# A change to a kernel

A Trainium2 kernel in Tile for eight cores. Each change is traced through the code before it is run; then its result is given, and at the end why.

## The inputs

From the reference program:

~~~python
D_MODEL = 2048
BATCH = 1
SEQ = 256
DEPTH = 1
PLE_DIM = 256
CHUNK = 128
SGU_GROUPS = 8
SGU_GROUP_DIM = 128
SGU_WIDTH = SGU_GROUPS * SGU_GROUP_DIM
SB_HEADS = 8
SB_HEAD_DIM = 128
SB_WIDTH = SB_HEADS * SB_HEAD_DIM
Q_BLOCK = 128
FFN_HIDDEN = ((8 * D_MODEL + 3 * 256 - 1) // (3 * 256)) * 256
EPS = 1e-6
IN_COLS = 2 * SGU_WIDTH + 3 * SB_WIDTH + 2 * D_MODEL
N_MEM = 256
D_MIX = D_MODEL
D_CONV = 3 * D_MIX // 8
D_POOL = 3 * D_MIX // 8
D_XATT = D_MIX // 4
CONV_HEAD_DIM = 128
CONV_HEADS = D_CONV // CONV_HEAD_DIM
CONV_WIDTH = 3
POOL_WINDOWS = (2, 4, 8, 16)
POOL_GROUPS = len(POOL_WINDOWS)
POOL_GROUP_DIM = D_POOL // POOL_GROUPS
XATT_HEADS = 4
XATT_HEAD_DIM = D_XATT // XATT_HEADS
D_FF = ((8 * D_MODEL // 3 + 255) // 256) * 256
FFN_CONV_WIDTH = 3
D_IN = 3 * D_CONV + D_POOL + D_XATT
_drawn_inputs = setup_float32
def setup_float32(seed=0):
    out = dict(first_inputs(seed))
    for name, value in second_inputs(seed + 1).items():
        if name != "x":
            out[name + "_2"] = value
    return out
def setup_float32(seed=0):
    import zlib
    import numpy as np
    out = dict(_drawn_inputs(seed))
    spreads = {}
    factors = {'sgu_norm_g': 4.246,
     'q_norm_g': 6.023,
     'k_norm_g': 6.213,
     'ple_norm_g': 6.022,
     'g_mem_2': 8.0,
     'pool_scale_2': 8.798,
     'ffn_conv_b_2': 26.861,
     'g_ffn_2': 5.13}
    for name, (base, spread) in spreads.items():
        noise = np.random.default_rng([zlib.crc32(name.encode()), seed]).standard_normal(out[name].shape)
        drawn = base * np.exp(spread * noise) if base else spread * noise
        out[name] = __import__('jax').numpy.asarray(drawn.astype(out[name].dtype))
    for name, factor in factors.items():
        out[name] = (out[name] * factor).astype(out[name].dtype)
    return out
def setup_inputs():
    return {k: jnp.asarray(v).astype(jnp.bfloat16) for k, v in setup_float32(0).items()}
~~~

## The kernel

This version passes the check below. Parts that the changes do not touch are left out, as marked.

~~~python
from concourse import mybir
import concourse.bass as bass
import numpy as np
import ml_dtypes
AF = mybir.ActivationFunctionType
ALU = mybir.AluOpType
AX = mybir.AxisListType
BF = mybir.dt.bfloat16
F32 = mybir.dt.float32
CORES = ("core_a", "core_b", "hbm")
EPS = 1e-6
T = 128
HID = 704
SHARED = (
    ("f1", 6, ('ut', 'us', 'c1', 'c0', 'pt_', 'pT', 'xc', 'th', 'om', 'ee', 't0', 'x5', 'm4', 'qn')),
    ("f2", 5, ('plwa', 'plwb', 'ev', 'cc', 'sg', 'zc')),
    ("h5", 11, ('ym', 'qb', 'um', 'wt', 'wT', 'sq', 'qT', 'pb', 'pbT', 'mg', 'jk', 'jf', 'gvt', 'fo', 'dg', 'cv', 'Y', 'M', 'xg')),
)
def input_shard_spec():
    c = CORES
    return {
        "sgu_norm_g": (None, c, None),
        "w_s": (None, c, None, None),
        "b_s": (None, c, None),
        "w_up_a": (None, None, c),
        "w_up_b": (None, None, c),
        "w_o": (None, None, c),
        "ffn_norm_g": (None, c),
        "w_ffn_out": (None, c, None),
        "ple_norm_g": (None, c),
        "w_ple_gate": (None, None, c),
        "w_ple": (None, None, c),
        "g_mix_2": (None, c),
        "conv_w_2": (None, None, c),
        "w_out_2": (None, None, c),
        "g_ffn_2": (None, c),
        "w_down_2": (None, None, c),
        "g_final_2": (c,),
    }
def _bands():
    out = np.zeros((4, 128, 3, 128), np.float32)
    s = np.arange(128)[:, None]
    t = np.arange(128)[None, :]
    for g, k in enumerate((2, 4, 8, 16)):
        inside = (s <= t) & (s > t - k)
        out[g, :, 0, :] = inside / np.minimum(t + 1.0, k) - (s == t)
        out[g, :, 1, :] = inside / float(k) - (s == t)
        out[g, :, 2, :] = (s - 128 > t - k) / float(k)
    return out.reshape(4, 128, 384)
def kernel(tc, ins, outs):
    nc = tc.nc
    out = outs[0]
    V, S, G, P = nc.vector, nc.scalar, nc.gpsimd, nc.tensor
    groups = [list(range(8))]
# ... lines 55 to 60 left out
    with ExitStack() as es:
# ... lines 62 to 64 left out
        def sb(shape, dt=BF, name=None, tag=None, bufs=None):
            kw = {}
            for sh, n, names in SHARED:
                if name in names:
                    tag, bufs = sh, n
            if tag:
                kw["tag"] = tag
            if bufs:
                kw["bufs"] = bufs
            return pool.tile(shape, dt, name=name, **kw)
        def mmps(shape, dt=F32, name="mm"):
            return pp.tile(shape, dt, name=name, tag="mm", bufs=4)
        def tpps(shape, dt=F32, name="tp"):
            return pp.tile(shape, dt, name=name, tag="tp", bufs=2)
        def smps(shape, dt=F32, name="sm"):
            return pp.tile(shape, dt, name=name, tag="sm", bufs=2)
        stream = []
        ahead_ns = [3300]
        def wdma(o, i):
            d = nc.sync.dma_start(out=o, in_=i)
            n = 1
            for v in o.shape:
                n *= v
            run = i.shape[-1] * 2
            ns = n * 2 / 330.0 * (2 if run < 512 else 1)
            ahead = ns
            for prev, pns in reversed(stream):
                if ahead > ahead_ns[0]:
                    tc.add_manual_dep(
                        d.ins, prev.ins.name,
                        mybir.DependencyInfo(mybir.DependencyClass.Sync, mybir.DependencyReason.DATA),
                        reason="bounded weight stream",
                    )
                    break
                ahead += pns
            stream.append((d, ns))
            return d
        x_d = ins["x"][0]
        cst = sb([128, 384], name="cst")
        nc.sync.dma_start(out=cst[:], in_=consts_d[:])
        identb, upper = cst[:, 0:128], cst[:, 128:256]
        arow = sb([16, 128], name="arow")
        nc.scalar.dma_start(out=arow[:], in_=ins["attn_norm_g"][0].rearrange("(k p) -> k p", p=128))
        xt = sb([128, 2, 2048], name="xt", tag="xm")
        for h in range(2):
            wdma(xt[:, h, :], x_d[h * 128:(h + 1) * 128, :])
        pid = nc.sync.partition_id()
        gpid = nc.gpsimd.partition_id()
        R2 = sb([128, 22528], name="R2")
        gb = [sb([128, 2, 8, 256], name=f"G{i}") for i in range(3)]
        stats = {nm: sb([128, 2, 8], F32, name="St" + nm) for nm in ("x1", "x2", "x3", "x4", "fin")}
        cc = es.enter_context(tc.collective(
            replica_groups=groups, sems=32,
            shared_outs=[t[:] for t in gb] + [R2[:, 0:12288]] + [t[:] for t in stats.values()]))
        sems = iter(cc.sems)
        prowA = sb([32, 128], name="prowA")
        V.memset(prowA[:], 0.0)
        prowB = sb([80, 128], name="prowB")
        V.memset(prowB[:], 0.0)
        def prow_dma(tile, r0, n, src):
            return G.dma_start(out=tile[r0:r0 + n, 0:src.shape[-1]], in_=src)
        prow_dma(prowA, 8, 1, ins["q_norm_g"][:, :])
        prow_dma(prowA, 9, 1, ins["k_norm_g"][:, :])
        prow_dma(prowA, 10, 1, ins["sgu_norm_g"][0])
        ws_raw = sb([128, 128], name="ws_raw")
        G.dma_start(out=ws_raw[:], in_=ins["w_s"][0, 0])
        bs_bc = sb([128, 128], name="bs_bc")
        for i, nm in enumerate(("ffn_norm_g", "ple_norm_g", "g_mix_2", "g_ffn_2")):
            prow_dma(prowA, 2 * i, 2, ins[nm][0].rearrange("(k p) -> k p", p=128))
        G.dma_start(out=bs_bc[:], in_=ins["b_s"][0, 0:1, :].to_broadcast([128, 128]))
        R0 = sb([128, 22528], name="R0", tag="R0")
        wq = R0[:, 0:16 * 512].rearrange("p (k n) -> p k n", k=16)
        wu = R0[:, 8192:8192 + 2048].rearrange("p (k n) -> p k n", k=16)
# ... lines 138 to 157 left out
        for k0 in range(0, 16, 8):
            wdma(wo[:, k0:k0 + 8], ins["w_o"][0].rearrange("(k p) n -> p k n", p=128)[:, k0:k0 + 8])
        def load_ffn_in(w, src, chunks=slice(0, 5), step=4):
            r = src.rearrange("(k p) n -> p k n", p=128)
            for c0, cn, o, half in ((0, 384, 0, 0), (0, 384, 768, 1), (384, 320, 384, 0), (640, 64, 704, 1),
                                    (384, 256, 1152, 1))[chunks]:
                kn = 16 if cn < 128 else step
                for k0 in range(0, 16, kn):
                    wdma(w[:, k0:k0 + kn, o:o + cn],
                         r[:, k0:k0 + kn, bass.ds(pid * HID + half * 5632 + c0, cn)])
        def load_ffn_out(w, src):
            r = src[0:640].rearrange("(k p) n -> p k n", p=128)
            for k0 in range(5):
                wdma(w[:, k0], r[:, k0])
            wdma(w[0:64, 5], src[640:704])
        wfi = R2[:].rearrange("p (k n) -> p k n", k=16)
        ahead_ns[0] = 1300
        load_ffn_in(wfi, ins["w_ffn_in"][0], step=2)
        ones_f = sb([128, 128], F32, name="ones_f")
        V.memset(ones_f[:], 1.0)
        ones_b = sb([128, 1], name="ones_b")
        V.memset(ones_b[:], 1.0)
        mhalf = sb([128, 4], F32, name="mhalf")
        V.memset(mhalf[:], -0.5)
        identf = sb([128, 128], F32, name="identf")
        V.tensor_copy(identf[:], identb)
        masked = cst[:, 256:384]
        ga_ps = smps([128, 16], BF)
        P.transpose(ga_ps[:], arow[:], cst[0:16, 0:16])
        ga_col = sb([128, 16], F32, name="ga_col")
        V.tensor_copy(ga_col[:], ga_ps[:])
        means = []
        def rms_pow(dst, ss, n, width):
            tmp = sb([128, width], F32, name="rmstmp", tag=f"rmstmp{width}", bufs=3)
            V.tensor_scalar(tmp[:], ss, 1.0 / n, EPS, op0=ALU.mult, op1=ALU.add)
            means.append(tmp)
            G.tensor_tensor(out=dst, in0=tmp[:], in1=mhalf[:, 0:width], op=ALU.pow)
        def row_bc(rc):
            dg = sb([128, 128], F32, name="dg", tag="dg", bufs=2)
            V.tensor_scalar(dg[:], identf[:], rc[:], None, op0=ALU.mult)
            rp = smps([128, T])
            P.matmul(rp[:], ones_f[:], dg[:], start=True, stop=True)
            rb = sb([128, T], F32, name="rb", tag="rb", bufs=3)
            V.tensor_copy(rb[:], rp[:])
            return rb
        def sumsq_rows(src, junk, h):
            ss = sb([128, 1], F32, name="ss", tag="ss", bufs=4)
            if h == 0:
                S.activation(junk, src[:, h, :], AF.Square, accum_out=ss[:])
            else:
                V.scalar_tensor_tensor(junk, src[:, h, :], 1.0, src[:, h, :],
                                       op0=ALU.mult, op1=ALU.mult, accum_out=ss[:])
            rr = sb([128, 1], F32, name="rr", tag="rr", bufs=4)
            rms_pow(rr[:], ss[:], 2048, 1)
            return rr
        def transpose_rows(src, dstT, gcol, h, parts=(0, 1)):
            for b in parts:
                tp = tpps([128, 8, 128], BF)
                for j in range(8):
                    k = b * 8 + j
                    P.transpose(tp[:, j, :], src[:, h, k * 128:(k + 1) * 128], identb)
                if b == 0:
                    V.tensor_tensor(dstT[:, 0:8, h * T:(h + 1) * T], tp[:],
                                    gcol[:, 0:8].unsqueeze(2).to_broadcast([128, 8, T]), op=ALU.mult)
                else:
                    for j in range(8):
                        S.activation(dstT[:, 8 + j, h * T:(h + 1) * T], tp[:, j, :], AF.Copy,
                                     scale=gcol[:, 8 + j:9 + j])
        def bc3(ap, n):
            return ap.unsqueeze(1).to_broadcast([ap.shape[0], n, ap.shape[1]])
        class Ex:
            def __init__(self, name, i):
                self.g = gb[i]
                self.st = stats.get(name)
            def send(self, h, tile):
                sem = next(sems)
                inc = cc.remote_dma_broadcast_einops(self.g[:, h], tile, remote_sem=sem,
                                                     repeat="R p f -> S p R f")
                cc.wait_inc(sem, inc, acquire=[self.g[:, h]])
            def send_stat(self, h, tile):
                sem = next(sems)
                inc = cc.remote_dma_broadcast_einops(self.st[:, h], tile, remote_sem=sem,
                                                     repeat="R p f -> S p (R f)")
                cc.wait_inc(sem, inc, acquire=[self.st[:, h]])
            def kr(self, h):
                return self.g[:, h].rearrange("p r (a t) -> p (r a) t", a=2)
        class Rs:
            def __init__(self, i):
                self.src = gb[i]
                self.dst = gb[i + 1]
            def go(self, h):
                sem = next(sems)
                inc = cc.remote_dma_broadcast_einops(self.dst[:, h], self.src[:, h], remote_sem=sem,
                                                     rearrange="R p S f -> S p R f")
                cc.wait_inc(sem, inc, acquire=[self.dst[:, h]])
            def total(self, h):
                ps = mmps([128, 256])
                for r in range(8):
                    P.matmul(ps[:], identb, self.dst[:, h, r, :], start=(r == 0), stop=(r == 7))
                return ps
        def send_x(ex, h, xf, gcols):
            xg = sb([128, 2, T], name="xg", tag="xg", bufs=2)
            V.tensor_scalar(xg[:, 0, :], xf[:, 0, :], pc[:, gcols:gcols + 1], None, op0=ALU.mult)
            S.activation(xg[:, 1, :], xf[:, 1, :], AF.Copy, scale=pc[:, gcols + 1:gcols + 2])
            ex.send(h, xg[:].rearrange("p a t -> p (a t)"))
            sq = sb([128, 2, T], name="sq", tag="sq", bufs=2)
            S.activation(sq[:], xf[:], AF.Square)
            def stat():
                sp = smps([128, 1])
                for j in range(2):
                    P.matmul(sp[:], sq[:, j, :], ones_b[:], start=(j == 0), stop=(j == 1))
                ssb = sb([128, 1], F32, name="ssb", tag="ssb", bufs=2)
                V.tensor_copy(ssb[:], sp[:])
                ex.send_stat(h, ssb[:])
            return stat
        def rstd_of(ex, h):
            tot = sb([128, 1], F32, name="tot", tag="tot", bufs=2)
            V.tensor_reduce(tot[:], ex.st[:, h, :], axis=AX.X, op=ALU.add)
            rc = sb([128, 1], F32, name="rc", tag="rc", bufs=4)
            rms_pow(rc[:], tot[:], 2048, 1)
            return rc
        def bc3(ap, n):
            return ap.unsqueeze(1).to_broadcast([ap.shape[0], n, ap.shape[1]])
        def warm(fn):
            S.activation(wcol[:], mhalf[:, 0:1], fn)
        wcol = sb([128, 1], F32, name="wcol")
        warm(AF.Gelu_apprx_tanh)
        hT = sb([128, 16, 256], name="hT", tag="hT")
        for h in range(2):
            transpose_rows(xt, hT, ga_col, h)
        ex1 = Ex("y", 0)
        rx = [sumsq_rows(xt, gb[2][:, h].rearrange("p r f -> p (r f)"), h) for h in range(2)]
        xms = means[-2:]
        HS = [slice(0, T), slice(T, 2 * T)]
        ps1 = [mmps([128, 512]) for h in range(2)]
        rbx = sb([128, 256], F32, name="rbx")
        for k0 in range(0, 16, 4):
            for h in range(2):
                for k in range(k0, k0 + 4):
                    P.matmul(ps1[h][:], hT[:, k, HS[h]], wq[:, k, :], start=(k == 0), stop=(k == 15))
            if k0 == 8:
                for h in range(2):
                    dg = sb([128, 128], F32, name="dg", tag="dg", bufs=2)
                    V.tensor_scalar(dg[:], identf[:], rx[h][:], None, op0=ALU.mult)
                    rp = smps([128, T])
                    P.matmul(rp[:], ones_f[:], dg[:], start=True, stop=True)
# ... lines 304 to 322 left out
        def gates(j, ks):
            if pg[j // 2] is None:
                pg[j // 2] = mmps([128, 2, 256])
            for k in ks:
                P.matmul(pg[j // 2][:, j % 2, :], wg[:, k, j * 128:(j + 1) * 128], hT[:, k, :],
                         start=(k == 0), stop=(k == 15))
        gvt, qn, vn, tq, qT, z, th, tw, py, pm, rqk = [[None, None] for _ in range(11)]
        Y = [sb([128, 2, T], name="Y", tag="Y", bufs=2) for h in range(2)]
# ... lines 331 to 336 left out
            jk = sb([128, 2, 128], name="jk", tag="jk", bufs=2)
# ... lines 338 to 349 left out
        def att_values(h):
            V.tensor_scalar(va[:, h, :], ps1[h][:, 256:384], rx[h][:], None, op0=ALU.mult)
        def gate_values(h):
            gvt[h] = sb([128, 128], F32, name="gvt", tag="gvt", bufs=2)
            S.activation(gvt[h][:], ps1[h][:, 384:512], AF.Gelu_apprx_tanh, scale=rx[h][:])
            jv = sb([128, 128], name="jv", tag="jv", bufs=2)
            S.activation(jv[:], gvt[h][:], AF.Square, accum_out=ssv[:, h:h + 1])
        def gate_norm():
            rms_pow(rv[:], ssv[:], 128, 2)
            for h in range(2):
                vn[h] = sb([128, 128], name="vn", tag="vn", bufs=2)
                V.tensor_scalar(vn[h][:], gvt[h][:], rv[:, h:h + 1], None, op0=ALU.mult)
        def transpose_qk(h):
            tq[h] = tpps([128, 2, 128])
            for j in range(2):
                P.transpose(tq[h][:, j, :], qn[h][:, j, :], identf[:])
            qT[h] = sb([128, T], F32, name="qT", tag="qT", bufs=2)
            S.copy(qT[h][:], tq[h][:, 0, :])
            V.tensor_scalar(kTs[:, HS[h]], tq[h][:, 1, :], gqk[:], None, op0=ALU.mult)
        def scores(h):
            nk = (h + 1) * 128
            z[h] = tpps([128, 256])
            P.matmul(z[h][:, nk - 128:nk], identb, masked, start=True, stop=False)
            P.matmul(z[h][:, nk - 128:nk], qT[h][:], kTs[:, nk - 128:nk], start=False, stop=True)
            if h:
                P.matmul(z[h][:, 0:128], qT[h][:], kTs[:, 0:128], start=True, stop=True)
            th[h] = sb([128, 256], F32, name="th", tag="th", bufs=2)
            S.activation(th[h][:, 0:nk], z[h][:, 0:nk], AF.Tanh, scale=0.5)
        def gate_mix(h):
            pm[h] = smps([128, T])
            P.matmul(pm[h][:], vn[h][:], wsT[:], start=True, stop=True)
# ... lines 381 to 388 left out
            wt = sb([128, 256], name="wt", tag="wt", bufs=2)
# ... lines 390 to 393 left out
        def mix_values(h):
            wT = sb([128, 2, 128], name="wT", tag="wT", bufs=2)
            V.tensor_copy(wT[:, 0:h + 1, :], tw[h][:, 0:h + 1, :])
            py[h] = smps([128, T])
            for j in range(h + 1):
                P.matmul(py[h][:], va[:, j, :], wT[:, j, :], start=(j == 0), stop=(j == h))
            S.copy(Y[h][:, 1, :], py[h][:])
        def spatial(h):
            ym = sb([128, T], F32, name="ym", tag="ym", bufs=2)
            V.scalar_tensor_tensor(ym[:], pm[h][:], pc[:, 10:11], bs_bc[:], op0=ALU.mult, op1=ALU.add)
            V.tensor_tensor(Y[h][:, 0, :], ym[:], ut[:, HS[h]], op=ALU.mult)
        ex2 = Ex("m", 1)
        pu = mmps([128, 256])
        def project_u(ks):
            for k in ks:
                P.matmul(pu[:], wu[:, k, :], hT[:, k, :], start=(k == 0), stop=(k == 15))
# ... lines 410 to 441 left out
        ex3 = Ex("x1", 2)
# ... lines 443 to 465 left out
            mg = sb([128, 2, T], name="mg", tag="mg", bufs=2)
# ... lines 467 to 470 left out
        for h in range(2):
            g = ex2.kr(h)
            ps = mmps([128, 2, T])
            for j in range(2):
                for k in range(16):
# ... lines 476 to 479 left out
            xf = sb([128, 2, T], F32, name=f"x1{h}", tag=f"xf{h}", bufs=2)
            V.scalar_tensor_tensor(xf[:], ps[:], 0.5, xr[h][:], op0=ALU.mult, op1=ALU.add)
            x1.append(xf)
            stat = send_x(ex3, h, xf, 0)
        stat()
        R1b = R1
        wfo = R1b[:].rearrange("p (k n) -> p k n", k=6)
        ahead_ns[0] = 2400
        load_ffn_out(wfo, ins["w_ffn_out"][0])
        mem = sb([128, 2, 2048], name="mem", tag="xm")
        for h in range(2):
            wdma(mem[:, h, :], ins["mem_2"][0, h * 128:(h + 1) * 128, :])
        R0b = sb([128, 22528], name="R0b", tag="R0")
        wup = R0b[:].rearrange("p (k n) -> p k n", k=16)
        load_ffn_in(wup, ins["w_up_2"][0], slice(0, 2))
        def hid_cols(w, k, kind, i):
            o = {"g": 0, "m": 640, "u": 768}[kind] + i * 128
            return w[:, k, o:o + 128]
        GROUPS = ([("g", 0), ("g", 1), ("g", 2)], [("u", 0), ("u", 1), ("u", 2)],
                  [("g", 3), ("g", 4), ("m", 0)], [("u", 3), ("u", 4)])
        def load_late_params():
            prow_dma(prowB, 0, 16, ins["g_mem_2"][0].rearrange("(k p) -> k p", p=128))
            prow_dma(prowB, 16, 3, ins["conv_w_2"][0])
            prow_dma(prowB, 19, 8, ins["pool_scale_2"][0].rearrange("(k p) -> k p", p=96))
            for j in range(4):
                src = ins["ffn_conv_w_2"][0, j] if j < 3 else ins["ffn_conv_b_2"][0]
                for half in range(2):
                    G.dma_start(
                        out=prowB[27 + 11 * j + 5 * half:32 + 11 * j + 5 * half, :],
                        in_=src[bass.ds(gpid * HID + half * 5632, 640)].rearrange("(k p) -> k p", p=128))
                    G.dma_start(
                        out=prowB[37 + 11 * j:38 + 11 * j, 64 * half:64 * half + 64],
                        in_=src[bass.ds(gpid * HID + half * 5632 + 640, 64)].unsqueeze(0))
            gfin = sb([128, 256], name="gfin")
            G.dma_start(out=gfin[:], in_=ins["g_final_2"][:].unsqueeze(0).to_broadcast([128, 256]))
            return gfin
        def ffn_up_group(w, g, blocks):
            ps = mmps([128, len(blocks), T])
            for bi, (kind, i) in enumerate(blocks):
                for k in range(16):
                    P.matmul(ps[:, bi, :], hid_cols(w, k, kind, i), g[:, k, :], start=(k == 0), stop=(k == 15))
            return ps
        act1 = [sb([128, 6, T], name=f"act{h}") for h in range(2)]
        for h in range(2):
            V.memset(act1[h][64:128, 5, :], 0.0)
        rb4 = [None, None]
        gfin = None
        sg4 = [None, None]
        late = []
        for gi, blocks in enumerate(GROUPS):
            n = len(blocks)
            for h in range(2):
                act = act1[h]
                ps = ffn_up_group(wfi, ex3.kr(h), blocks)
                if gi == 0:
                    rb4[h] = row_bc(rstd_of(ex3, h))
                    if h:
                        gfin = load_late_params()
                ev = sb([128, 3, T], F32, name="ev", tag="ev", bufs=3)
                V.tensor_tensor(ev[:, 0:n, :], ps[:], bc3(rb4[h][:], n), op=ALU.mult)
                while late:
                    late.pop()()
                if gi in (0, 2):
                    sg = sg4[h] = sb([128, 3, T], F32, name="sg", tag="sg", bufs=2)
                    if gi == 2:
                        um = sb([64, T], F32, name="um", tag="um", bufs=2)
                        S.copy(um[:], ev[64:128, 2, :])
                        S.activation(sg[0:64, 2, :], ev[0:64, 2, :], AF.Silu)
                        S.activation(sg[:, 0:2, :], ev[:, 0:2, :], AF.Silu)
                        def edge(act=act, sg=sg, um=um):
                            V.tensor_tensor(act[0:64, 5, :], sg[0:64, 2, :], um[:], op=ALU.mult)
                        late.append(edge)
                    else:
                        S.activation(sg[:], ev[:], AF.Silu)
                else:
                    b0 = 0 if gi == 1 else 3
                    V.tensor_tensor(act[:, b0:b0 + n, :], sg4[h][:, 0:n, :], ev[:, 0:n, :], op=ALU.mult)
        R2b = R2
        wpg = R2b[:, 0:4096].rearrange("p (k n) -> p k n", k=16)
        wpl = R2b[:, 4096:4608].rearrange("p (k n) -> p k n", k=2)
        wi2 = R2b[:, 4608:4608 + 8192].rearrange("p (k n) -> p k n", k=16)
        wkv = R2b[:, 12800:12800 + 3072].rearrange("p (k n) -> p k n", k=16)
        wo2 = R2b[:, 15872:15872 + 4096].rearrange("p (r a n) -> p r a n", r=8, a=2)
        wpr = R2b[:, 19968:19968 + 2048].rearrange("p (r n) -> p r n", r=8)
        for k0 in range(0, 16, 8):
            wdma(wpg[:, k0:k0 + 8], ins["w_ple_gate"][0].rearrange("(k p) n -> p k n", p=128)[:, k0:k0 + 8])
        wdma(wpl[:], ins["w_ple"][0].rearrange("(k p) n -> p k n", p=128))
        pt_ = sb([128, 2, 256], name="pt_")
        wdma(pt_[:], ins["p"][0, 0].rearrange("(h p) n -> p h n", p=128))
        kv = ins["w_kv_2"][0].rearrange("(k p) n -> p k n", p=128)
        wdma(wkv[:, :, 0:128], kv[:, :, bass.ds((pid // 2) * 128, 128)])
        wdma(wkv[:, :, 128:192], kv[:, :, bass.ds(pid * 64 + 512, 64)])
        i2 = ins["w_in_2"][0].rearrange("(k p) n -> p k n", p=128)
        for k0 in range(0, 16, 8):
            for j in range(4):
                wdma(wi2[:, k0:k0 + 8, j * 96:(j + 1) * 96], i2[:, k0:k0 + 8, bass.ds(pid * 96 + 768 * j, 96)])
            wdma(wi2[:, k0:k0 + 8, 384:512], i2[:, k0:k0 + 8, bass.ds((pid // 2) * 128 + 3072, 128)])
        o2 = ins["w_out_2"][0]
        wdma(wo2[0:96, :, 0, :], o2[0:768].rearrange("(r p) n -> p r n", p=96))
        for a in range(2):
            wdma(wo2[96:128, :, a, :], o2[1536:2048].rearrange("(r a p) n -> a p r n", p=32, a=2)[a])
        wdma(wpr[0:96], o2[768:1536].rearrange("(r p) n -> p r n", p=96))
        plw = [sb([96, 4, 192], name="plw" + c) for c in "ab"]
        for i in range(2):
            wdma(plw[i][:], ins["pool_w_2"][0, 2 * i:2 * i + 2].rearrange("g (i p) d -> p (g i) d", p=96))
        band = sb([128, 3, 128], name="band")
        wdma(band[:], bands_d[:].rearrange("g s n -> (g s) n")[bass.ds((pid // 2) * 128, 128), :]
             .rearrange("s (a t) -> s a t", a=3))
        load_ffn_in(wup, ins["w_up_2"][0], slice(2, 5))
        mT = sb([128, 16, 256], name="mT", tag="hT")
        pB_ps = smps([128, 80], BF)
        P.transpose(pB_ps[:], prowB[:], cst[0:80, 0:80])
        pcB = sb([128, 80], F32, name="pcB")
        V.tensor_copy(pcB[:], pB_ps[:])
        rm = [sumsq_rows(mem, mT[:, 8 * h:8 * h + 8, :].rearrange("p k t -> p (k t)"), h) for h in range(2)]
        for h in range(2):
            V.tensor_scalar(mem[:, h, :], mem[:, h, :], rm[h][:], None, op0=ALU.mult)
        rs1 = Rs(0)
        ex5 = Ex("x2", 2)
        def ffn_out_q(h, q):
            flat = rs1.src[:, h].rearrange("p s (a t) -> p (s a) t", a=2)
            ps = mmps([128, 4, T])
            for b in range(4):
                c0 = (q * 4 + b) * 128
                for k in range(6):
                    P.matmul(ps[:, b, :], wfo[:, k, c0:c0 + 128], act1[h][:, k, :],
                             start=(k == 0), stop=(k == 5))
            if q % 2 == 0:
                S.copy(flat[:, q * 4:q * 4 + 4, :], ps[:])
            else:
                V.tensor_copy(flat[:, q * 4:q * 4 + 4, :], ps[:])
            if q == 3:
                rs1.go(h)
        x2 = []
        def x2_of(h):
            xf = sb([128, 2, T], F32, name=f"x2{h}", tag=f"xf{h}", bufs=2)
            V.tensor_tensor(xf[:], x1[h][:], rs1.total(h)[:].rearrange("p (a t) -> p a t", a=2), op=ALU.add)
            x2.append(xf)
            return send_x(ex5, h, xf, 2)
        for q in range(4):
            ffn_out_q(0, q)
            transpose_rows(mem, mT, pcB[:, 0:16], q // 2, (q % 2,))
        for q in range(3):
            ffn_out_q(1, q)
        stat = x2_of(0)
        ffn_out_q(1, 3)
        stat()
        R1c = R1
        wdn = R1c[:].rearrange("p (r k n) -> p r k n", r=8, k=6)
        V.memset(wdn[64:128, :, 5, :], 0.0)
        dsrc = ins["w_down_2"][0].rearrange("(r k) n -> r k n", r=8)
        for r in range(8):
            wdma(wdn[:, r, 0:5], dsrc[r, 0:640].rearrange("(k p) n -> p k n", p=128))
        wdma(wdn[0:64, :, 5], dsrc[:, 640:704].rearrange("r p n -> p r n"))
        pT = sb([128, 2, 256], name="pT")
        tp = tpps([128, 2, 2, 128], BF)
        for h in range(2):
            for j in range(2):
                P.transpose(tp[:, j, h, :], pt_[:, h, j * 128:(j + 1) * 128], identb)
        S.copy(pT[:], tp[:].rearrange("p j h t -> p j (h t)"))
        ps = mmps([128, 256])
        for k in range(16):
            P.matmul(ps[:], wkv[:, k, 0:128], mT[:, k, :], start=(k == 0), stop=(k == 15))
        kT2 = sb([128, 256], F32, name="kT2")
        S.copy(kT2[:], ps[:])
        pleh = sb([128, 2, 256], name="pleh")
        ps = mmps([128, 2, 256])
        for j in range(2):
            for k in range(2):
                P.matmul(ps[:, j, :], wpl[:, k, j * 128:(j + 1) * 128], pT[:, k, :], start=(k == 0), stop=(k == 1))
        S.mul(pleh[:], ps[:], 0.5)
        v2 = sb([128, 2, 64], name="v2")
        ps = mmps([128, 2, 64])
        for h in range(2):
            for k in range(16):
                P.matmul(ps[:, h, :], mT[:, k, HS[h]], wkv[:, k, 128:192], start=(k == 0), stop=(k == 15))
        S.copy(v2[:], ps[:])
        stat = x2_of(1)
        def fold_pool():
            pwT = sb([96, 2, 8, 96], name="pwT", tag="xm")
            for dh in range(2):
                tp = tpps([96, 8, 96], BF)
                for gi in range(8):
                    P.transpose(tp[:, gi, :], plw[gi // 4][:, gi % 4, dh * 96:(dh + 1) * 96], cst[0:96, 0:96])
                for g4 in range(4):
                    V.tensor_scalar(pwT[:, dh, 2 * g4:2 * g4 + 2, :], tp[:, 2 * g4:2 * g4 + 2, :],
                                    pcB[0:96, 19 + 2 * g4 + dh:20 + 2 * g4 + dh], None, op0=ALU.mult)
            for g4 in range(4):
                ps = mmps([96, 2, 256])
                for i in range(2):
                    for dh in range(2):
                        P.matmul(ps[:, i, :], pwT[:, dh, 2 * g4 + i, :], wpr[0:96, 2 * g4 + dh, :],
                                 start=(dh == 0), stop=(dh == 1))
                S.copy(wo2[0:96, 2 * g4:2 * g4 + 2, 1, :], ps[:])
        ex6 = Ex("x3", 0)
        x3 = []
        stat1 = stat
        for h in range(2):
            g = ex5.kr(h)
            ps = mmps([128, 2, T])
            for j in range(2):
                for k in range(16):
                    P.matmul(ps[:, j, :], wpg[:, k, j * 128:(j + 1) * 128], g[:, k, :],
                             start=(k == 0), stop=(k == 15))
            rb = row_bc(rstd_of(ex5, h))
            t0 = sb([128, 2, T], F32, name="t0", tag="t0", bufs=2)
            V.tensor_tensor(t0[:], ps[:], bc3(rb[:], 2), op=ALU.mult)
            S.activation(t0[:], t0[:], AF.Tanh, scale=0.5)
            stat1()
            V.scalar_tensor_tensor(t0[:], t0[:], 1.0, pleh[:, :, HS[h]], op0=ALU.add, op1=ALU.mult)
            xf = sb([128, 2, T], F32, name=f"x3{h}", tag=f"xf{h}", bufs=2)
            V.tensor_tensor(xf[:], t0[:], x2[h][:], op=ALU.add)
            x3.append(xf)
            stat1 = send_x(ex6, h, xf, 4)
# ... lines 694 to 698 left out
        for h in range(2):
# ... lines 700 to 703 left out
            qb = sb([128, T], F32, name="qb", tag="qb", bufs=2)
# ... lines 705 to 710 left out
            rc = rstd_of(ex6, h)
            psc = mmps([96, 3, T])
            def conv_group(j):
                for k in range(16):
                    P.matmul(psc[:, j, :], wi2[:, k, j * 96:(j + 1) * 96], g[:, k, :], start=(k == 0), stop=(k == 15))
            conv_group(1)
            sc_ps = tpps([128, 256])
            P.matmul(sc_ps[:], qb[:], kT2[:], start=True, stop=True)
            mx = sb([128, 1], F32, name="mx", tag="mx", bufs=2)
            V.tensor_reduce(mx[:], sc_ps[:], axis=AX.X, op=ALU.max)
            scl = sb([128, 1], F32, name="scl", tag="scl", bufs=2)
            V.tensor_scalar(scl[:], rc[:], 128.0 ** -0.5, None, op0=ALU.mult)
            nmx = sb([128, 1], F32, name="nmx", tag="nmx", bufs=2)
            V.tensor_scalar(nmx[:], mx[:], scl[:], -1.0, op0=ALU.mult, op1=ALU.mult)
            ee = sb([128, 256], F32, name="ee", tag="ee", bufs=2)
            sm = sb([128, 1], F32, name="smx", tag="smx", bufs=2)
            S.activation(ee[:], sc_ps[:], AF.Exp, scale=scl[:], bias=nmx[:], accum_out=sm[:])
            rb = row_bc(rc)
            V.tensor_scalar(pvn[h][:], pspv[:], rc[:], None, op0=ALU.mult)
            conv_group(2)
            rsm = sb([128, 1], F32, name="rsm", tag="rsm", bufs=2)
            V.reciprocal(rsm[:], sm[:])
            pb = sb([128, 256], name="pb", tag="pb", bufs=2)
            V.tensor_scalar(pb[:], ee[:], rsm[:], None, op0=ALU.mult)
            M = sb([128, 2, T], name="M", tag="M", bufs=2)
            pl = smps([96, T])
            P.matmul(pl[:], pvn[h][:], band[:, h, :], start=True, stop=(h == 0))
            if h:
                P.matmul(pl[:], pvn[0][:], band[:, 2, :], start=False, stop=True)
            tp = tpps([128, 2, 128], BF)
            for j in range(2):
                P.transpose(tp[:, j, :], pb[:, j * 128:(j + 1) * 128], identb)
            S.copy(M[0:96, 1, :], pl[:])
            pbT = sb([128, 2, 128], name="pbT", tag="pbT", bufs=2)
            S.copy(pbT[:], tp[:])
            zc = sb([96, 2, T], F32, name="zc", tag="zc", bufs=2)
# ... lines 747 to 750 left out
            cv = sb([96, T], F32, name="cv", tag="cv", bufs=2)
# ... lines 752 to 766 left out
        ex8 = Ex("x4", 2)
# ... lines 768 to 794 left out
        BI = {("g", i): i for i in range(5)}
# ... lines 796 to 799 left out
        def send_act(h, a):
            sem = next(sems)
            inc = cc.remote_dma_broadcast_einops(
                actg[:, h, a], act2[h][:, 3 * a:3 * a + 3, :].rearrange("p k t -> p (k t)"), remote_sem=sem,
                repeat="R p f -> S p R f")
            cc.wait_inc(sem, inc, acquire=[actg[:, h, a]])
        late = []
        rb9 = [None, None]
        for h in range(2):
            g = ex8.kr(h)
            act = act2[h]
            o = 2 + h * T
            sg = None
            for gi, blocks in enumerate(GROUPS):
                n = len(blocks)
                ps = ffn_up_group(wup, g, blocks)
                if (h, gi) == (0, 0):
                    rb9[0] = row_bc(rstd_of(ex8, 0))
                if (h, gi) == (0, 2):
                    rb9[1] = row_bc(rstd_of(ex8, 1))
                b0 = BI[blocks[0]]
                nb = n - 1 if gi == 2 else n
                V.tensor_tensor(yb[:, b0:b0 + nb, o:o + T], ps[:, 0:nb, :], bc3(rb9[h][:], nb), op=ALU.mult)
                if gi == 2:
                    V.tensor_tensor(yb[:, 10, o:o + T], ps[:, 2, :], rb9[h][:], op=ALU.mult)
                while late:
                    late.pop()()
                c = sb([128, 3, T], F32, name="cc", tag="cc", bufs=2)
                c1 = sb([128, 3, T], name="c1", tag="c1", bufs=2)
                c0 = sb([128, 3, T], name="c0", tag="c0", bufs=2)
                for bi, blk in enumerate(blocks):
                    b = BI[blk]
                    S.activation(c[:, bi, :], yb[:, b, o:o + T], AF.Identity,
                                 scale=pcB[:, 49 + b:50 + b], bias=pcB[:, 60 + b:61 + b])
                    V.tensor_scalar(c1[:, bi, :], yb[:, b, o - 1:o - 1 + T], pcB[:, 38 + b:39 + b], None, op0=ALU.mult)
                    V.tensor_scalar(c0[:, bi, :], yb[:, b, o - 2:o - 2 + T], pcB[:, 27 + b:28 + b], None, op0=ALU.mult)
                V.tensor_tensor(c1[:, 0:n, :], c1[:, 0:n, :], c0[:, 0:n, :], op=ALU.add)
                V.tensor_tensor(c[:, 0:n, :], c[:, 0:n, :], c1[:, 0:n, :], op=ALU.add)
                if gi in (0, 2):
                    sg = sb([128, 3, T], F32, name="sg", tag="sg", bufs=2)
                    if gi == 2:
                        um = sb([64, T], F32, name="um", tag="um", bufs=2)
                        S.copy(um[:], c[64:128, 2, :])
                        S.activation(sg[0:64, 2, :], c[0:64, 2, :], AF.Silu)
                        S.activation(sg[:, 0:2, :], c[:, 0:2, :], AF.Silu)
                        def edge(act=act, sg=sg, um=um):
                            V.tensor_tensor(act[0:64, 5, :], sg[0:64, 2, :], um[:], op=ALU.mult)
                        late.append(edge)
# ... lines 848 to 853 left out
        exf = Ex("fin", 2)
        def down(h):
            ps = mmps([128, 256])
            n = 0
            for a in range(2):
                for r in range(8):
                    for i in range(3):
                        k = 3 * a + i
                        P.matmul(ps[:], actg[:, h, a, r, i * T:(i + 1) * T], wdn[:, r, k, :],
                                 start=(n == 0), stop=(n == 47))
                        n += 1
            x5 = sb([128, 256], F32, name="x5", tag="x5", bufs=2)
            V.tensor_tensor(x5[:], ps[:], x4t[h][:], op=ALU.add)
            fo = sb([128, 256], name="fo", tag="fo", bufs=2)
            V.tensor_tensor(fo[:], x5[:], gfin[:], op=ALU.mult)
            exf.send(h, fo[:])
            jf = sb([128, 256], name="jf", tag="jf", bufs=2)
            ssf = sb([128, 1], F32, name="ssf", tag="ssf", bufs=2)
            S.activation(jf[:], x5[:], AF.Square, accum_out=ssf[:])
            exf.send_stat(h, ssf[:])
        def write_half(h):
            rc = rstd_of(exf, h)
            ob = sb([128, 2048], name=f"ob{h}", tag=("xm", "hT")[h])
            V.tensor_scalar(ob[:], exf.g[:, h].rearrange("p r f -> p (r f)"), rc[:], None, op0=ALU.mult)
            nc.sync.dma_start(out=out[0, h * 128:(h + 1) * 128, :], in_=ob[:])
        down(0)
        down(1)
        write_half(0)
        write_half(1)
~~~

## The check

Each version is built for the chip and then run in the instruction-level simulator with its race detector on. The run must end, and the outputs must be finite and agree with the reference within bounds. A version can fail by a data race, a semaphore race, a deadlock, NaN or inf, wrong values, a read of memory that it has not written, or a refusal by the build. The simulator fills memory that was never written with NaN and refuses most reads of bytes that still belong to an earlier tile. Tile gives a tile its slot at its first write; tiles of one tag take their slots in the order in which the code first writes them, while other ready work may be reordered; a deadlock over slots is found when the kernel is built.

## Change 1, to the kernel above

~~~diff
--- before.py
+++ after.py
@@ -14,7 +14,7 @@
 SHARED = (
     ("f1", 6, ('ut', 'us', 'c1', 'c0', 'pt_', 'pT', 'xc', 'th', 'om', 'ee', 't0', 'x5', 'm4', 'qn')),
     ("f2", 5, ('plwa', 'plwb', 'ev', 'cc', 'sg', 'zc')),
-    ("h5", 11, ('ym', 'qb', 'um', 'wt', 'wT', 'sq', 'qT', 'pb', 'pbT', 'mg', 'jk', 'jf', 'gvt', 'fo', 'dg', 'cv', 'Y', 'M', 'xg')),
+    ("h5", 10, ('ym', 'qb', 'um', 'wt', 'wT', 'sq', 'qT', 'pb', 'pbT', 'mg', 'jk', 'jf', 'gvt', 'fo', 'dg', 'cv', 'Y', 'M', 'xg')),
 )
 def input_shard_spec():
     c = CORES
@@ -31,6 +31,8 @@
         "w_ple_gate": (None, None, c),
         "w_ple": (None, None, c),
         "g_mix_2": (None, c),
+        "g_mem_2": (None, c),
+        "w_kv_2": (None, c, None),
         "conv_w_2": (None, None, c),
         "w_out_2": (None, None, c),
         "g_ffn_2": (None, c),
@@ -113,9 +115,11 @@
         R2 = sb([128, 22528], name="R2")
         gb = [sb([128, 2, 8, 256], name=f"G{i}") for i in range(3)]
         stats = {nm: sb([128, 2, 8], F32, name="St" + nm) for nm in ("x1", "x2", "x3", "x4", "fin")}
+        KV = 388
+        kvr = sb([128, 4096], name="kvr")
         cc = es.enter_context(tc.collective(
-            replica_groups=groups, sems=32,
-            shared_outs=[t[:] for t in gb] + [R2[:, 0:12288]] + [t[:] for t in stats.values()]))
+            replica_groups=groups, sems=33,
+            shared_outs=[t[:] for t in gb] + [R2[:, 0:12288], kvr[:]] + [t[:] for t in stats.values()]))
         sems = iter(cc.sems)
         prowA = sb([32, 128], name="prowA")
         V.memset(prowA[:], 0.0)
@@ -172,7 +176,9 @@
             wdma(w[0:64, 5], src[640:704])
         wfi = R2[:].rearrange("p (k n) -> p k n", k=16)
         ahead_ns[0] = 1300
-        load_ffn_in(wfi, ins["w_ffn_in"][0], step=2)
+        load_ffn_in(wfi, ins["w_ffn_in"][0], slice(0, 3), step=2)
+        ahead_ns[0] = 3300
+        load_ffn_in(wfi, ins["w_ffn_in"][0], slice(3, 5))
         ones_f = sb([128, 128], F32, name="ones_f")
         V.memset(ones_f[:], 1.0)
         ones_b = sb([128, 1], name="ones_b")
@@ -194,7 +200,7 @@
             G.tensor_tensor(out=dst, in0=tmp[:], in1=mhalf[:, 0:width], op=ALU.pow)
         def row_bc(rc):
             dg = sb([128, 128], F32, name="dg", tag="dg", bufs=2)
-            V.tensor_scalar(dg[:], identf[:], rc[:], None, op0=ALU.mult)
+            V.tensor_scalar(dg[:], identf[:], rc, None, op0=ALU.mult)
             rp = smps([128, T])
             P.matmul(rp[:], ones_f[:], dg[:], start=True, stop=True)
             rb = sb([128, T], F32, name="rb", tag="rb", bufs=3)
@@ -282,7 +288,7 @@
             S.activation(wcol[:], mhalf[:, 0:1], fn)
         wcol = sb([128, 1], F32, name="wcol")
         warm(AF.Gelu_apprx_tanh)
-        hT = sb([128, 16, 256], name="hT", tag="hT")
+        hT = kvr[:].rearrange("p (k t) -> p k t", k=16)
         for h in range(2):
             transpose_rows(xt, hT, ga_col, h)
         ex1 = Ex("y", 0)
@@ -483,22 +489,21 @@
             stat = send_x(ex3, h, xf, 0)
         stat()
         R1b = R1
+        mkv = sb([128, 4096], name="mkv", tag="xm")
+        wkv = mkv[:, 0:2048].rearrange("p (k n) -> p k n", k=2)
+        memc = mkv[:, 2048:2560].rearrange("p (h n) -> p h n", h=2)
+        wdma(wkv[:], ins["w_kv_2"][0].rearrange("(k p) n -> p k n", p=128))
+        wdma(memc[:], ins["mem_2"][0].rearrange("(h p) n -> p h n", p=128)[:, :, bass.ds(pid * 256, 256)])
         wfo = R1b[:].rearrange("p (k n) -> p k n", k=6)
         ahead_ns[0] = 2400
         load_ffn_out(wfo, ins["w_ffn_out"][0])
-        mem = sb([128, 2, 2048], name="mem", tag="xm")
-        for h in range(2):
-            wdma(mem[:, h, :], ins["mem_2"][0, h * 128:(h + 1) * 128, :])
-        R0b = sb([128, 22528], name="R0b", tag="R0")
-        wup = R0b[:].rearrange("p (k n) -> p k n", k=16)
-        load_ffn_in(wup, ins["w_up_2"][0], slice(0, 2))
         def hid_cols(w, k, kind, i):
             o = {"g": 0, "m": 640, "u": 768}[kind] + i * 128
             return w[:, k, o:o + 128]
         GROUPS = ([("g", 0), ("g", 1), ("g", 2)], [("u", 0), ("u", 1), ("u", 2)],
                   [("g", 3), ("g", 4), ("m", 0)], [("u", 3), ("u", 4)])
         def load_late_params():
-            prow_dma(prowB, 0, 16, ins["g_mem_2"][0].rearrange("(k p) -> k p", p=128))
+            prow_dma(prowB, 0, 2, ins["g_mem_2"][0].rearrange("(k p) -> k p", p=128))
             prow_dma(prowB, 16, 3, ins["conv_w_2"][0])
             prow_dma(prowB, 19, 8, ins["pool_scale_2"][0].rearrange("(k p) -> k p", p=96))
             for j in range(4):
@@ -532,7 +537,7 @@
                 act = act1[h]
                 ps = ffn_up_group(wfi, ex3.kr(h), blocks)
                 if gi == 0:
-                    rb4[h] = row_bc(rstd_of(ex3, h))
+                    rb4[h] = row_bc(rstd_of(ex3, h)[:])
                     if h:
                         gfin = load_late_params()
                 ev = sb([128, 3, T], F32, name="ev", tag="ev", bufs=3)
@@ -558,17 +563,13 @@
         wpg = R2b[:, 0:4096].rearrange("p (k n) -> p k n", k=16)
         wpl = R2b[:, 4096:4608].rearrange("p (k n) -> p k n", k=2)
         wi2 = R2b[:, 4608:4608 + 8192].rearrange("p (k n) -> p k n", k=16)
-        wkv = R2b[:, 12800:12800 + 3072].rearrange("p (k n) -> p k n", k=16)
-        wo2 = R2b[:, 15872:15872 + 4096].rearrange("p (r a n) -> p r a n", r=8, a=2)
-        wpr = R2b[:, 19968:19968 + 2048].rearrange("p (r n) -> p r n", r=8)
+        wo2 = R2b[:, 15904:15904 + 4096].rearrange("p (r a n) -> p r a n", r=8, a=2)
+        wpr = R2b[:, 20000:20000 + 2048].rearrange("p (r n) -> p r n", r=8)
         for k0 in range(0, 16, 8):
             wdma(wpg[:, k0:k0 + 8], ins["w_ple_gate"][0].rearrange("(k p) n -> p k n", p=128)[:, k0:k0 + 8])
         wdma(wpl[:], ins["w_ple"][0].rearrange("(k p) n -> p k n", p=128))
         pt_ = sb([128, 2, 256], name="pt_")
         wdma(pt_[:], ins["p"][0, 0].rearrange("(h p) n -> p h n", p=128))
-        kv = ins["w_kv_2"][0].rearrange("(k p) n -> p k n", p=128)
-        wdma(wkv[:, :, 0:128], kv[:, :, bass.ds((pid // 2) * 128, 128)])
-        wdma(wkv[:, :, 128:192], kv[:, :, bass.ds(pid * 64 + 512, 64)])
         i2 = ins["w_in_2"][0].rearrange("(k p) n -> p k n", p=128)
         for k0 in range(0, 16, 8):
             for j in range(4):
@@ -585,15 +586,62 @@
         band = sb([128, 3, 128], name="band")
         wdma(band[:], bands_d[:].rearrange("g s n -> (g s) n")[bass.ds((pid // 2) * 128, 128), :]
              .rearrange("s (a t) -> s a t", a=3))
-        load_ffn_in(wup, ins["w_up_2"][0], slice(2, 5))
-        mT = sb([128, 16, 256], name="mT", tag="hT")
-        pB_ps = smps([128, 80], BF)
-        P.transpose(pB_ps[:], prowB[:], cst[0:80, 0:80])
+        R0b = sb([128, 22528], name="R0b", tag="R0")
+        wup = R0b[:].rearrange("p (k n) -> p k n", k=16)
+        load_ffn_in(wup, ins["w_up_2"][0])
         pcB = sb([128, 80], F32, name="pcB")
-        V.tensor_copy(pcB[:], pB_ps[:])
-        rm = [sumsq_rows(mem, mT[:, 8 * h:8 * h + 8, :].rearrange("p k t -> p (k t)"), h) for h in range(2)]
-        for h in range(2):
-            V.tensor_scalar(mem[:, h, :], mem[:, h, :], rm[h][:], None, op0=ALU.mult)
+        kvp = mkv[:, 2560:2560 + 512].rearrange("p (k t) -> p k t", k=2)
+        kvs = R2[:, 12800:12800 + 8 * KV].rearrange("p (r f) -> p r f", r=8)
+        kvd = kvr[:, 0:8 * KV].rearrange("p (r f) -> p r f", r=8)
+        def mem_transpose():
+            pB_ps = smps([128, 80], BF)
+            P.transpose(pB_ps[:], prowB[:], cst[0:80, 0:80])
+            V.tensor_copy(pcB[:], pB_ps[:])
+            mss = sb([128, 2], F32, name="mss")
+            mjk = sb([128, 256], name="mjk", tag="cv", bufs=2)
+            for h in range(2):
+                S.activation(mjk[:], memc[:, h, :], AF.Square, accum_out=mss[:, h:h + 1])
+            hl = sb([128, 4], name="hl")
+            V.tensor_copy(hl[:, 0:2], mss[:])
+            V.tensor_tensor(hl[:, 2:4], mss[:], hl[:, 0:2], op=ALU.subtract)
+            V.tensor_copy(kvs[:, :, 384:388], hl[:].unsqueeze(1).to_broadcast([128, 8, 4]))
+            tp = tpps([128, 2, 256], BF)
+            for k in range(2):
+                for h in range(2):
+                    P.transpose(tp[:, k, HS[h]], memc[:, h, k * 128:(k + 1) * 128], identb)
+            for k in range(2):
+                V.tensor_scalar(kvp[:, k, :], tp[:, k, :], pcB[:, k:k + 1], None, op0=ALU.mult)
+        def mem_keys(pair):
+            ps = mmps([128, 2, 256])
+            for i in range(2):
+                for k in range(2):
+                    P.matmul(ps[:, i, :], wkv[:, k, (2 * pair + i) * 128:(2 * pair + i + 1) * 128], kvp[:, k, :],
+                             start=(k == 0), stop=(k == 1))
+            dst = kvs[:, 4 * pair:4 * pair + 4, 0:256].rearrange("p (i c) t -> p i c t", c=2)
+            for c in range(2):
+                (S.copy if c else V.tensor_copy)(dst[:, :, c, :], ps[:])
+        def mem_values(h):
+            ps = mmps([128, 512])
+            for k in range(2):
+                P.matmul(ps[:], kvp[:, k, HS[h]], wkv[:, k, 512:1024], start=(k == 0), stop=(k == 1))
+            (S.copy if h else V.tensor_copy)(kvs[:, :, 256 + 64 * h:320 + 64 * h],
+                                             ps[:].rearrange("p (r f) -> p r f", r=8))
+        def mem_send():
+            sem = next(sems)
+            inc = cc.remote_dma_broadcast_einops(kvd, kvs, remote_sem=sem, rearrange="R p S f -> S p R f")
+            cc.wait_inc(sem, inc, acquire=[kvd])
+        def mem_finish():
+            ps = mmps([128, KV])
+            for r in range(8):
+                P.matmul(ps[:], identb, kvd[:, r, :], start=(r == 0), stop=(r == 7))
+            mst = sb([128, 2], F32, name="mst")
+            V.tensor_reduce(mst[:], ps[:, 384:388].rearrange("p (l h) -> p h l", l=2), axis=AX.X, op=ALU.add)
+            rm = sb([128, 2], F32, name="rm")
+            rms_pow(rm[:], mst[:], 2048, 2)
+            for h in range(2):
+                V.tensor_scalar(v2[:, h, :], ps[:, 256 + 64 * h:320 + 64 * h], rm[:, h:h + 1], None, op0=ALU.mult)
+                rb = row_bc(rm[:, h:h + 1])
+                V.tensor_tensor(kT2[:, HS[h]], ps[:, HS[h]], rb[:], op=ALU.mult)
         rs1 = Rs(0)
         ex5 = Ex("x2", 2)
         def ffn_out_q(h, q):
@@ -618,9 +666,15 @@
             return send_x(ex5, h, xf, 2)
         for q in range(4):
             ffn_out_q(0, q)
-            transpose_rows(mem, mT, pcB[:, 0:16], q // 2, (q % 2,))
-        for q in range(3):
-            ffn_out_q(1, q)
+        mem_transpose()
+        ffn_out_q(1, 0)
+        mem_keys(0)
+        mem_keys(1)
+        ffn_out_q(1, 1)
+        mem_values(0)
+        mem_values(1)
+        mem_send()
+        ffn_out_q(1, 2)
         stat = x2_of(0)
         ffn_out_q(1, 3)
         stat()
@@ -637,23 +691,15 @@
             for j in range(2):
                 P.transpose(tp[:, j, h, :], pt_[:, h, j * 128:(j + 1) * 128], identb)
         S.copy(pT[:], tp[:].rearrange("p j h t -> p j (h t)"))
-        ps = mmps([128, 256])
-        for k in range(16):
-            P.matmul(ps[:], wkv[:, k, 0:128], mT[:, k, :], start=(k == 0), stop=(k == 15))
-        kT2 = sb([128, 256], F32, name="kT2")
-        S.copy(kT2[:], ps[:])
         pleh = sb([128, 2, 256], name="pleh")
         ps = mmps([128, 2, 256])
         for j in range(2):
             for k in range(2):
                 P.matmul(ps[:, j, :], wpl[:, k, j * 128:(j + 1) * 128], pT[:, k, :], start=(k == 0), stop=(k == 1))
         S.mul(pleh[:], ps[:], 0.5)
+        kT2 = sb([128, 256], F32, name="kT2")
         v2 = sb([128, 2, 64], name="v2")
-        ps = mmps([128, 2, 64])
-        for h in range(2):
-            for k in range(16):
-                P.matmul(ps[:, h, :], mT[:, k, HS[h]], wkv[:, k, 128:192], start=(k == 0), stop=(k == 15))
-        S.copy(v2[:], ps[:])
+        mem_finish()
         stat = x2_of(1)
         def fold_pool():
             pwT = sb([96, 2, 8, 96], name="pwT", tag="xm")
@@ -681,7 +727,7 @@
                 for k in range(16):
                     P.matmul(ps[:, j, :], wpg[:, k, j * 128:(j + 1) * 128], g[:, k, :],
                              start=(k == 0), stop=(k == 15))
-            rb = row_bc(rstd_of(ex5, h))
+            rb = row_bc(rstd_of(ex5, h)[:])
             t0 = sb([128, 2, T], F32, name="t0", tag="t0", bufs=2)
             V.tensor_tensor(t0[:], ps[:], bc3(rb[:], 2), op=ALU.mult)
             S.activation(t0[:], t0[:], AF.Tanh, scale=0.5)
@@ -725,7 +771,7 @@
             ee = sb([128, 256], F32, name="ee", tag="ee", bufs=2)
             sm = sb([128, 1], F32, name="smx", tag="smx", bufs=2)
             S.activation(ee[:], sc_ps[:], AF.Exp, scale=scl[:], bias=nmx[:], accum_out=sm[:])
-            rb = row_bc(rc)
+            rb = row_bc(rc[:])
             V.tensor_scalar(pvn[h][:], pspv[:], rc[:], None, op0=ALU.mult)
             conv_group(2)
             rsm = sb([128, 1], F32, name="rsm", tag="rsm", bufs=2)
@@ -814,9 +860,9 @@
                 n = len(blocks)
                 ps = ffn_up_group(wup, g, blocks)
                 if (h, gi) == (0, 0):
-                    rb9[0] = row_bc(rstd_of(ex8, 0))
+                    rb9[0] = row_bc(rstd_of(ex8, 0)[:])
                 if (h, gi) == (0, 2):
-                    rb9[1] = row_bc(rstd_of(ex8, 1))
+                    rb9[1] = row_bc(rstd_of(ex8, 1)[:])
                 b0 = BI[blocks[0]]
                 nb = n - 1 if gi == 2 else n
                 V.tensor_tensor(yb[:, b0:b0 + nb, o:o + T], ps[:, 0:nb, :], bc3(rb9[h][:], nb), op=ALU.mult)
@@ -871,11 +917,12 @@
             ssf = sb([128, 1], F32, name="ssf", tag="ssf", bufs=2)
             S.activation(jf[:], x5[:], AF.Square, accum_out=ssf[:])
             exf.send_stat(h, ssf[:])
+        obs = sb([128, 2, 2048], name="obs", tag="xm")
         def write_half(h):
             rc = rstd_of(exf, h)
-            ob = sb([128, 2048], name=f"ob{h}", tag=("xm", "hT")[h])
-            V.tensor_scalar(ob[:], exf.g[:, h].rearrange("p r f -> p (r f)"), rc[:], None, op0=ALU.mult)
-            nc.sync.dma_start(out=out[0, h * 128:(h + 1) * 128, :], in_=ob[:])
+            ob = obs[:, h, :]
+            V.tensor_scalar(ob, exf.g[:, h].rearrange("p r f -> p (r f)"), rc[:], None, op0=ALU.mult)
+            nc.sync.dma_start(out=out[0, h * 128:(h + 1) * 128, :], in_=ob)
         down(0)
         down(1)
         write_half(0)
~~~

### Trace

1. Hunks in order.
- h5 goes from 11 to 10 slots.
- The spec shards `g_mem_2` and the rows of `w_kv_2`.
- `kvr` [128,4096] joins `shared_outs`; sems 32 to 33.
- The wfi load is split 0:3 and 3:5 with a new stream bound.
- `row_bc` takes an access pattern; visible callers add `[:]`.
- `hT` becomes a view of `kvr`.
- `mkv` replaces `mem` in tag xm. The wup load and R0b move later. prowB takes 2 rows.
- `wkv` leaves R2; wo2 and wpr shift by 32.
- The mem path becomes `mem_transpose`, `mem_keys`, `mem_values`, `mem_send`, `mem_finish`.
- The outputs become one tile, `obs`, in xm.

2. Sharding. w_kv_2 has 2048 rows, so each core holds 256, and "(k p)" gives k=2. g_mem_2 gives 256 values, hence two prowB rows and pcB columns 0 and 1. memc takes columns `pid * 256`. Does the shard order match pid? The unchanged pair `w_ffn_out` (rows by c) and w_ffn_in (`pid * HID`) needs the same equality to give right values, so it does. prowB rows 2..15 are zero from the memset, and columns from 16 keep their numbers.

3. R2 layout. wi2 ends at 4608+8192 = 12800. kvs takes 8*388 = 3104, ending at 15904. wo2 ends at 20000 and wpr at 22048, below 22528. actg arrives in `R2[:, 0:12288]`, below kvs. kvs overlays wfi with k from 9 to 11. Its first write is in `mem_transpose`, after every `ffn_up_group(wfi, ...)` in the code, and Tile orders the write after those reads.

4. Is every byte of kvs written before the send? Pair 0 writes r 0..3 and pair 1 writes r 4..7, columns 0:256. `dst[:, :, c, :]` is [128,2,256], the shape of ps. Core r = 4*pair+2i+c gets head 2*pair+i = r//2, as the removed `(pid // 2) * 128` did. Values h=0 fill 256:320 and h=1 fill 320:384, with core r taking columns 512+64r as before. hl fills 384:388 for all eight r. All 388 columns are written.

5. Sum and statistics. `mem_finish` adds eight blocks into [128,388] fp32, 1552 bytes, inside one 2 KiB bank, start at r=0 and stop at r=7. hl holds hi0, hi1, lo0, lo1; "p (l h) -> p h l" pairs hi_h with lo_h, and the reduction gives [128,2]. The hi parts alone would carry bf16 rounding; the lo parts recover it. `rms_pow(..., 2048, 2)` uses `mhalf[:, 0:2]`, which exists.

The token is the partition of v2 and the column of kT2. v2 is scaled by `rm[:, h:h + 1]`; kT2 by `row_bc`, whose ones-times-diagonal product puts rm[t] in column t. Normalising after the projection is linear and equal. Rounding the partial keys to bf16 adds an error of ordinary bf16 size.

6. Operands. `mss - hl[:, 0:2]` writes columns 2:4 of hl, disjoint from its input, and both inputs are in SBUF. Each Vector read of ps has one PSUM tensor; rb and the scalar are in SBUF. GpSimd's pow touches SBUF only. tp [128,2,256] bf16 is 1024 bytes. In `mem_keys` group i=0 is complete before i=1 starts on other columns, so the bit clearing that the Trainium skill describes for a shared PSUM bank spoils no open sum.

7. Could a peer write kvd while this core still reads hT from the same bytes? hT is last read by the projections and `gates`. A peer's kvs write follows its wfi matmuls, which read `ex3.kr(h)`, holding x1 from every core. x1 comes from ex2, whose mg belongs to the gated merge (partly left out: its lines between 410 and 470). Besides this data chain, `cc.wait_inc(sem, inc, acquire=[kvd])` names the region, so its handover follows the local hT accesses. G2 shows the same form: sumsq junk is written there before ex3 acquires it. The columns of `kvr` from 3104 on are not sent.

8. Semaphores. Exactly one new `next(sems)`, in `mem_send`, is called once; 33 covers it. Each core calls in the same code order: rs1.go(0), mem_send, the send of x2 half 0, rs1.go(1). mem_send needs no peer's later step, so no cycle across cores appears.

9. Tag xm. First writes run xt, mkv, pwT, obs. mkv's last readers are the matmuls in `mem_values`, before pwT's write in `fold_pool`. `mem_finish` reads kvd, not mkv. mkv columns 3072:4096 are unwritten and unread. obs is first written in `write_half(0)`, after pwT's matmuls. The two halves use different columns, and each is read only by its own output DMA.

10. Stream. Slices 0:3 and 3:5 cover the five chunks once. The wup load now stands behind the R2 loads, plw and band; those wait for wfi and f2 tiles whose readers never need wup. wup is first read at x4, so no cycle forms. mkv waits for xt, whose readers lie earlier.

11. Do ten h5 slots suffice? The tiles are 512 bytes or less. In the first part gvt has two until `gate_norm`, qT two until `scores`, wt until its transposes, wT until mix, Y two until the send; jk and dg are short. The order inside is partly left out (around 331 to 393). In the printed later parts M0, M1, qb, pb, pbT, cv, xg and sq overlap, with dg briefly: about nine even counted generously. mjk has tag cv but a name outside SHARED, so it forms its own two-slot tag and takes no h5 slot. No printed point holds ten with an eleventh first write pending.

12. Space. kvr equals the old hT tag at 8 KiB, and mkv and obs equal the old xm tile. mjk adds 1 KiB, the small columns a little, and h5 gives back 512 bytes. Growth is under 1 KiB; the total cannot be formed.

13. New names. pcB is filled in `mem_transpose`, before kvp reads it and before fold_pool. kT2 and v2 are created before `mem_finish` is called. A `row_bc` call in unseen lines is not guessed at; all printed callers pass an access pattern.

14. Weighing. No certain fault was met. The riskiest new access is the remote write into kvr over hT, closed by `acquire=[kvd]` with the x1 exchange before it. Possible but unproven are the ten-slot h5 tag (deadlock at build) and space. The forecast is that this version passes.

Verdict before the run: it passes the check (chance of passing: 77 in 100).

### Result

The version passed the check.

## Why change 1 passed

A near version produced NaN or inf:

~~~text
concourse.bass_interp.WorkerFailure: Worker process crashed during simulation: 1 (exit code 1), 4 (exit code 1), 5 (exit code 1), 6 (exit code 1), 7 (exit code 1), 8 (exit code 1)
Worker 1 raised bass_rust.NonfiniteError: mss_1338 has 24 nan elements, 0.5859375%
(The other workers' errors are in this exception's `raised`, and on stderr.)
~~~

From that version to this one:

~~~diff
--- before.py
+++ after.py
@@ -602,5 +602,8 @@
             for h in range(2):
                 S.activation(mjk[:], memc[:, h, :], AF.Square, accum_out=mss[:, h:h + 1])
-            V.tensor_copy(kvs[:, :, 384:388], mss[:].bitcast(BF).unsqueeze(1).to_broadcast([128, 8, 4]))
+            hl = sb([128, 4], name="hl")
+            V.tensor_copy(hl[:, 0:2], mss[:])
+            V.tensor_tensor(hl[:, 2:4], mss[:], hl[:, 0:2], op=ALU.subtract)
+            V.tensor_copy(kvs[:, :, 384:388], hl[:].unsqueeze(1).to_broadcast([128, 8, 4]))
             tp = tpps([128, 2, 256], BF)
             for k in range(2):
@@ -629,9 +632,9 @@
             cc.wait_inc(sem, inc, acquire=[kvd])
         def mem_finish():
-            ps = mmps([128, 384])
+            ps = mmps([128, KV])
             for r in range(8):
-                P.matmul(ps[:], identb, kvd[:, r, 0:384], start=(r == 0), stop=(r == 7))
+                P.matmul(ps[:], identb, kvd[:, r, :], start=(r == 0), stop=(r == 7))
             mst = sb([128, 2], F32, name="mst")
-            V.tensor_reduce(mst[:], kvd[:, :, 384:388].bitcast(F32).rearrange("p r h -> p h r"), axis=AX.X, op=ALU.add)
+            V.tensor_reduce(mst[:], ps[:, 384:388].rearrange("p (l h) -> p h l", l=2), axis=AX.X, op=ALU.add)
             rm = sb([128, 2], F32, name="rm")
             rms_pow(rm[:], mst[:], 2048, 2)
~~~

The delicate place is the memory statistic. `mss` holds fp32 sums of squares, but `kvs` is bf16, so the sums must cross the exchange in bf16 columns 384:388.

The near version wrote `mss[:].bitcast(BF)` there. The low 16 bits of an fp32 sum are arbitrary, and read as bf16 some have an all-ones exponent with a nonzero fraction: NaN.

The message fits. 24 elements at 0.5859375% means 4096 read, which is 128 × 8 × 4, the broadcast view of `mss`; the eightfold repeat leaves 3 distinct bad halves. Six workers crashed; only worker 1's error is printed. The message names the tensor; that the low halves are at fault is worked out from the code.

This version sends numbers: `hl[:, 0:2]` is the bf16 rounding and `hl[:, 2:4]` the remainder, both finite. The identity matmul over `kvd[:, r, :]` adds all eight cores' four columns in fp32, and the reduction over "p (l h) -> p h l" adds remainder to rounding.

The Trainium skill's DVE scalar-operands page says that bit-vector mode passes raw bits; it does not say so of a plain copy, whose bf16 elements are read as numbers here. Whether the chip would have kept those bits was not run.

The trace in hindsight. Step 5 decided it, with step 4's check that all 388 columns are written: the statistic travels as rounding plus remainder.

Step 7 is false where it says `acquire=[kvd]` "names the region, so its handover follows the local hT accesses", and step 14 repeats it. `acquire=` holds back this core's later accesses of `kvd`; it does not order a peer's write after earlier hT reads. The printed order is the x1 chain step 7 also gives, and part of that (the gated merge) is left out.

Steps 11 and 12 rested on an estimate: slots partly in left-out lines, space not totalled. The pass settles both for the build. Step 3's `actg` range was also not printed in full.

To carry over. When fp32 values must cross a bf16 buffer, check whether raw halves are read as bf16 numbers on the way: low halves can be NaN patterns, while a rounding plus its remainder stays finite.
